# A change to a kernel

A Trainium2 kernel in raw Bass. Each change is traced through the code before it is run; then its result is given, and at the end why.

## The inputs

From the reference program:

~~~python
D_MODEL = 1024
BATCH = 1
SEQ = 256
DEPTH = 2
F32 = jnp.float32
CHUNK = 64
N_EVEN = (DEPTH + 1) // 2
N_ODD = DEPTH // 2
NORM_EPS = 1e-6
A_Q_HEADS = 8
A_KV_HEADS = 2
A_GROUP = A_Q_HEADS // A_KV_HEADS
A_HEAD_DIM = D_MODEL // 16
A_WINDOW = 128
A_WINDOW_CHUNKS = A_WINDOW // CHUNK
B_HEADS = 4
B_DK = D_MODEL // 8
B_DV = D_MODEL // 8
C_HEADS = 8
C_DK = D_MODEL // 16
C_DV = D_MODEL // 16
C_CONV = 4
D_HEADS = 4
D_DK = D_MODEL // 16
D_DV = D_MODEL // 8
ROPE_BASE = 10000.0
MOE_GROUPS = 4
MOE_EXPERTS_PER_GROUP = 8
MOE_TOP_K = 2
MOE_HIDDEN = D_MODEL // 8
EVEN_SPLITS = (A_Q_HEADS * A_HEAD_DIM, A_KV_HEADS * A_HEAD_DIM, A_KV_HEADS * A_HEAD_DIM,
               B_HEADS * B_DK, B_HEADS * B_DK, B_HEADS * B_DV, B_HEADS * B_DV)
EVEN_IN = sum(EVEN_SPLITS)
EVEN_MIX = A_Q_HEADS * A_HEAD_DIM + B_HEADS * B_DV
C_QKV = C_HEADS * (2 * C_DK + C_DV)
ODD_IN = sum(ODD_SPLITS)
ODD_MIX = C_HEADS * C_DV + D_HEADS * D_DV
~~~

The reference program's inputs, by name, type and shape:

~~~text
x: float32 [1, 256, 1024]
mix_norm: float32 [2, 1024]
moe_norm: float32 [2, 1024]
ev_w_in: float32 [1, 1024, 2816]
ev_w_out: float32 [1, 1024, 1024]
a_q_gain: float32 [1, 64]
a_k_gain: float32 [1, 64]
a_sinks: float32 [1, 8]
b_lb_logits: float32 [3, 512]
b_out_gain: float32 [1, 128]
od_w_in: float32 [1, 1024, 3600]
od_w_out: float32 [1, 1024, 1024]
c_conv_w: float32 [1, 4, 1536]
c_a_log: float32 [1, 8]
c_dt_bias: float32 [1, 8]
c_out_gain: float32 [1, 64]
d_out_gain: float32 [1, 4, 128]
d_out_bias: float32 [1, 4, 128]
moe_w_rg: float32 [2, 1024, 4]
moe_b_rg: float32 [2, 4]
moe_w_re: float32 [2, 1024, 32]
moe_b_re: float32 [2, 32]
moe_w_gate: float32 [2, 4, 8, 1024, 128]
moe_w_up: float32 [2, 4, 8, 1024, 128]
moe_w_down: float32 [2, 4, 8, 128, 1024]
~~~

## The kernel

This version passes the check below. Parts that the changes do not touch are left out, as marked.

~~~python
from contextlib import ExitStack
import numpy as np
import concourse.bass as bass
from concourse import mybir
F32 = mybir.dt.float32
F32R = mybir.dt.float32r
U8 = mybir.dt.uint8
ALU = mybir.AluOpType
ACT = mybir.ActivationFunctionType
AX = mybir.AxisListType.X
P = 128
T = 256
NT = T // P
D = 1024
KT = D // P
CH = 64
# ... lines 17 to 19 left out
G, E = 4, 8
# ... lines 21 to 24 left out
C_ID, C_TRIU, C_SLOW, C_STRIU, C_ONES, C_NEG, C_IOTA = (i * P for i in range(7))
C_DEC = 7 * P
C_COS = C_DEC + 4 * T
C_SIN = C_COS + 64
C_SEL = C_SIN + 64
# ... lines 30 to 42 stand in the diff
    c = np.zeros((P, C_END), np.float32)
    s, t = np.arange(P)[:, None], np.arange(P)[None, :]
    c[:, C_ID:C_ID + P] = s == t
# ... lines 46 to 50 left out
    c[:, C_IOTA:C_IOTA + P] = t
    tt = np.arange(T)[None, :]
# ... lines 53 to 60 left out
        c[:, C_SIN + 32 * i:C_SIN + 32 * (i + 1)] = np.sin(ang)
    c[:, C_SEL] = np.arange(P) < 64
    c[:, C_SEL + 1] = np.arange(P) >= 64
# ... lines 64 to 69 stand in the diff
    return np.stack([(s // (2 * h) == t // (2 * h)) & (s % (2 * h) < h) & (t % (2 * h) >= h)
                     for h in LEVELS], 1).astype(np.float32)
EVEN_CHUNKS = [("feat", 768, 384), ("feat", 1152, 384), ("feat", 1536, 256),
# ... lines 73 to 83 left out
def program(nc, x, mix_norm, moe_norm, ev_w_in, ev_w_out, a_q_gain, a_k_gain, a_sinks, b_lb_logits,
# ... lines 85 to 88 left out
    with ctx:
# ... lines 90 to 107 left out
        CT = sb("CT", [P, C_END])
# ... lines 109 to 111 left out
        PT = sb("PT", [P, 80])
        GP = sb("GP", [P, 2, KT])
# ... lines 114 to 125 left out
        ident = CT[:, C_ID:C_ID + P]
# ... lines 127 to 131 left out
            def take(self, name, shape, dt=F32):
                t = at(name, shape, self.at, dt)
                self.at += size(shape, dt)
                assert self.at <= self.end, (name, self.at, self.end)
                return t
# ... lines 137 to 169 left out
        TM = m.take("TM", [P, NT, 2064])
        cb = m.at
        CB = m.take("CB", [P, 12, T + 4])
# ... lines 173 to 182 left out
        UT = at("UT", [P, 3, 8, P], ht)
        XC = at("XC", [P, 2, 8, 64], ht + 4096)
        QC = at("QC", [P, 2, 8, 64], ht + 12288)
        YC = at("YC", [P, 8, NT, 64], gb)
        NTD = at("NTD", [P, 8, 384], base + NTD_SLOT * SLOT * 4)
# ... lines 188 to 197 left out
        PTR = m.take("PTR", [P, 4, T], F32R)
        YH = m.take("YH", [P, D], F32R)
        HL = at("HL", [P, NT, D], hh, F32R)
        m = Map(mix, END)
        HH = m.take("HH", [P, NT, D], F32R)
        XTRA = at("XTRA", [P, 2 * D], m.at)
# ... lines 204 to 212 stand in the diff
        HID = m.take("HID", [P, 2, P])
        HIDT = m.take("HIDT", [P, 2, P])
# ... lines 215 to 217 left out
        PS = ctx.enter_context(nc.psum_tensor("PS", [P, 8, 512], F32))
        sems = {}
        cnt = {}
        def sem(name):
            if name not in sems:
                sems[name] = ctx.enter_context(nc.semaphore(name))
            return sems[name]
        def done(ins, name, n=1):
            ins.then_inc(sem(name), n)
            cnt[name] = cnt.get(name, 0) + n
            return cnt[name]
        def linker(eng, name):
            def link(ins, also=None):
                if also is not None:
                    eng.wait_ge(sem(also), done(ins, also))
                else:
                    eng.wait_ge(sem(name), done(ins, name))
# ... lines 235 to 292 left out
        landed_value = [16 * sum(slot_at(e) == slot_at(i) for e in range(i + 1)) for i in range(len(plan))]
        GU_RING = 10
        def gate_up_raw(q, j):
            if q == QUADS:
                return SPW[:, 0:2 * D]
            s = (4 * q + j) % GU_RING
            return RAW[:, s, 0:2 * D] if s < 4 else XG[:, s - 4, :] if s < 8 else (XTRB, XTRA)[s - 8][:, :]
        def down_raw(q, j):
            return SPW[:, 2 * D:3 * D] if q == QUADS else XD[:, j, :] if q % 2 else RAW[:, j, 2 * D:3 * D]
# ... lines 302 to 312 stand in the diff
            else:
                eng.wait_ge(sem(f"dn_in{q % 2}"), 64 * ((4 - q % 2) * l + q // 2 + 1))
        @block.sync
        def _(sp):
# ... lines 317 to 320 left out
            def overflow(l):
                sp.wait_ge(sem("m_ovi"), l + 1)
                over = sp.value_load(OVI[0:1, l, 0:1], min_val=0, max_val=1)
                with sp.If(over > 0):
                    with sp.Fori(0, G * E) as e:
                        sp.wait_ge(sem(f"ov{l}_dve"), 3 * e + 3)
                        for j, w in enumerate((moe_w_gate, moe_w_up)):
# ... lines 328 to 335 left out
            def chunks_in(l, what):
                w = (w_in if what == "in" else w_out)[l]
                for c, (_, c0, n) in enumerate(CHUNKS[l] if what == "in" else OUT_CHUNKS):
                    i = slot_of[l, what, c]
                    if i == 2:
                        sp.dma_start(CT[:, P:], consts[:, P:]).then_inc(sem("ct_in"), 16)
                    s = slot_at(i)
                    if l and what == "in" and c < SLOTS:
                        sp.wait_ge(sem("dn"), downs(0, QUADS - 2))
# ... lines 345 to 347 left out
                    src = w[0, :, c0:c0 + n].rearrange("(k p) n -> p k n", p=P)
                    if i == 0:
                        sp.dma_start(raw[:, 0:2], src[:, 0:2]).then_inc(sem("first"), 16)
                        raw, src = raw[:, 2:], src[:, 2:]
                    sp.dma_start(raw, src).then_inc(sem(f"landed{s}"), 16)
            def experts_in(l):
                def load(kind, q, j, m):
                    g, e = divmod(4 * q + j, E)
                    if m < 2:
                        src = (moe_w_gate, moe_w_up)[m][l, g, e].rearrange("(p k) f -> p (k f)", p=P)
                        sp.dma_start(gate_up_raw(q, j)[:, m * D:(m + 1) * D], src).then_inc(sem(f"gu_in{q % 4}"), 16)
                    else:
                        sp.dma_start(down_raw(q, j), moe_w_down[l, g, e]).then_inc(sem(f"dn_in{q % 2}"), 16)
# ... lines 361 to 367 left out
                def gate_up_in(q):
                    sp.wait_ge(sem("gu"), gate_ups(l, q - 2))
# ... lines 370 to 372 left out
                def last_down_in():
                    q = QUADS - 1
                    sp.wait_ge(sem("dn"), downs(l, q - 2))
                    for b in range(2):
                        cs = slice(512 * b, 512 * b + 512)
                        for j in range(4):
                            g, e = divmod(4 * q + j, E)
                            sp.dma_start(down_raw(q, j)[:, cs], moe_w_down[l, g, e][:, cs]).then_inc(sem(f"last_in{b}"), 16)
                def down_in(q):
                    sp.wait_ge(sem("dn"), downs(l, q - 2))
# ... lines 383 to 486 left out
        def split_hi(act, i, j):
# ... lines 488 to 492 left out
            if plan[i][0] and i == slot_of[1, "in", 0]:
                act.wait_ge(sem("dn"), downs(0, ORDER[-1]))
# ... lines 495 to 528 left out
        def project_unit(pe, layer, what, c, j, inside=None):
# ... lines 530 to 538 left out
                for kk in range(2):
                    k = 2 * j + kk
                    for n in range(n_out):
                        bank = bank_of(layer, what, c, n)
# ... lines 543 to 562 left out
        MOV, MOF, MSL, MGS, MOG, MRS, MGR = mw(32), mw(2), mw(40), mw(10), mw(64), mw(10), mw(80)
        MHK, MHOT, MHX, MKS, MKB = mw(32), mw(32), mw(2), mw(2), mw(64)
# ... lines 565 to 570 left out
        def bc(ap, axis, shape):
            return ap.unsqueeze(axis).to_broadcast(shape)
        MSQ, GC = sm(4), sm(2 * KT)
        NH, MS, MSE, RS, MSC = sm(64), sm(2), sm(2), sm(2), sm(6)
        ASS, ARS, AMX, ASM, ADEN = sm(20), sm(20), sm(16), sm(16), sm(16)
        ARQ, ANB = sm(16), sm(16)
# ... lines 577 to 581 left out
        def rsqrt(pool, link, name, out, ss, tmp, scale, n=1, rows=slice(0, P)):
# ... lines 583 to 591 left out
        def _(pool):
# ... lines 593 to 596 left out
            def param(dst, src):
                pool.dma_start(dst, src).then_inc(sem("par_in"), 16)
# ... lines 599 to 701 left out
            cos, sin = (CT[:, c:c + 64].rearrange("p (i n) -> p i n", i=2).unsqueeze(2).to_broadcast([P, 2, 8, 32])
# ... lines 703 to 715 left out
            done(nc.gpsimd.tensor_tensor(out=SVC.rearrange("p (i n) -> p i n", i=2), in0=next(pk), in1=next(pk), op=ALU.mult),
                 "root")
# ... lines 718 to 724 stand in the diff
            for g in range(2):
                hs = slice(4 * g, 4 * g + 4)
                pool.wait_ge(sem(f"c_Y{g}"), 5)
                link(nc.gpsimd.tensor_copy(UT[CH:P, 0::2, hs, CH:P], YC[CH:P, hs, :, :].rearrange("p h i t -> p i h t")), also="c_ys")
            for n in range(4):
                pool.wait_ge(sem("sumsq"), 6 + n)
                c4 = slice(4 * n, 4 * n + 4)
# ... lines 732 to 736 left out
        def _(act):
# ... lines 738 to 751 left out
            def norm_hi(layer, kb):
                for k in (2 * kb, 2 * kb + 1):
                    act.wait_ge(sem("hT_ps"), 12 * layer + k + 1)
                    done(nc.scalar.activation(HTH[:, k, :], PS[:, NORM_BANK[k], 0:T], ACT.Copy,
                                              scale=GC[:, KT * layer + k:KT * layer + k + 1]), "hT_hi")
# ... lines 757 to 761 left out
            def evacuate(layer, c):
                kind, c0, w = CHUNKS[layer][c]
                o = outs_before[layer, "in", c]
                for n in range(NT if kind == "tok" else w // P):
                    chunk_done(act, layer, "in", c)
                    ps = PS[:, bank_of(layer, "in", c, n), :]
                    if kind == "tok":
                        dst = (TM[:, n, c0 - 1536:c0 - 1536 + w] if layer else
# ... lines 770 to 801 left out
            def router_input(l):
# ... lines 803 to 813 left out
                def gather_hi(c):
                    _, c0, w = OUT_CHUNKS[c]
                    done(nc.scalar.activation(HH[:, :, :].rearrange("p i (k q) -> p i k q", k=KT)[:, :, :, c0 // KT:(c0 + w) // KT],
                                              X[:, :, c0:c0 + w].rearrange("p i (q k) -> p i k q", k=KT), ACT.Copy), "m_hh")
# ... lines 818 to 827 left out
            def moe(l):
                act.wait_ge(sem("m_ld"), l + 1)
# ... lines 830 to 848 stand in the diff
                    act.wait_ge(sem("m_gs"), (G + 1) * l + NTH[q // 2] + 1)
                    if t >= 2:
                        act.wait_ge(sem("hid"), PARTS * l + t - 1)
                    o = 256 * (t % 2)
                    done(nc.scalar.activation(SIL[:, t % 2, :], PS[:, 0, o:o + P], ACT.Silu, scale=MRS[:, q:q + 1]), "silu")
                def hidden_T(t):
                    act.wait_ge(sem("hid_T"), PARTS * l + t + 1)
                    o = P * (t % 2)
# ... lines 857 to 875 stand in the diff
                over = act.value_load(OVI[0:1, l, 0:1], min_val=0, max_val=1)
                with act.If(over > 0):
                    act.wait_ge(sem(f"ov{l}_pe"), 1)
                    done(nc.scalar.activation(HTF[:, :, :].rearrange("p (b k) t -> p b (k t)", k=2), PS[:, 4:8, :], ACT.Copy),
                         f"ov{l}_act")
                    with act.Fori(0, G * E) as e:
                        act.wait_ge(sem(f"ov{l}_pe"), 3 * e + 2)
                        for i in range(NT):
                            ins = nc.scalar.activation(SIL[:, i, :], PS[:, 0, T * i:T * i + P], ACT.Silu, scale=RS[:, i:i + 1])
                        done(ins, f"ov{l}_act")
                        act.wait_ge(sem(f"ov{l}_pe"), 3 * e + 3)
                        done(nc.scalar.activation(HIDT[:, :, :], PS[:, 1, 0:T].rearrange("p (i n) -> p i n", i=2), ACT.Copy),
# ... lines 888 to 894 left out
            act.dma_start(CT[:, 0:P], consts[:, 0:P]).then_inc(sem("gain_in"), 16)
            act.dma_start(GR[0:2 * KT, :], mix_norm.rearrange("l (k p) -> (l k) p", p=P)).then_inc(sem("gain_in"), 16)
            norm(0)
            act.wait_ge(sem("pt_ps"), 1)
            act.wait_ge(sem("pt"), done(nc.scalar.activation(GC, PS[:, 7, 0:2 * KT], ACT.Copy), "pt"))
# ... lines 900 to 927 left out
            def k_rows():
                act.wait_ge(sem("a_T"), 3)
                done(nc.scalar.activation(KTT[:, :, :], PS[:, 4, :].rearrange("p (a t) -> p a t", a=2), ACT.Copy,
                                          scale=PT[:, 61:62]), "a_QT")
# ... lines 932 to 935 left out
            def softmax_exp(i):
                act.wait_ge(sem("a_mx"), i + 1)
                b = (4, 2)[i]
                for n in range(8):
                    c = 8 * i + n
                    nc.scalar.activation(SB[:, i, n, :], PS[:, b + n // 4, (n % 4) * P:(n % 4 + 1) * P], ACT.Exp,
                                         scale=ARQ[:, c:c + 1], bias=ANB[:, c:c + 1], accum_out=ADEN[:, c:c + 1])
# ... lines 943 to 1053 left out
            def inverse_X(g):
                act.wait_ge(sem(f"c_T{g}"), 1)
                to, ps = (a.rearrange("p n t -> p (n t)") for a in (XC[0:CH, g], PS[0:CH, g:g + 1, :]))
                done(nc.scalar.activation(to, ps, ACT.Copy), f"c_X{g}")
            def inverse_Q(g, L):
                act.wait_ge(sem(f"c_Q{g}"), L)
                to, ps = (a.rearrange("p n t -> p (n t)") for a in (QC[:, g], PS[:, 2 + g:3 + g, :]))
                if L == 6:
                    ins = nc.scalar.activation(to[CH:P], ps[CH:P], ACT.Copy)
                else:
                    h = 2 ** L
                    both = to.rearrange("p (q a c) -> p q a c", a=2, c=h)
                    src = ps[:, 0:256].rearrange("p (q c) -> p q c", c=h)
# ... lines 1067 to 1124 left out
        def _(dve):
            link = linker(dve, "dve_step")
            def tt(out, a, b, op):
                return nc.vector.tensor_tensor(out=out, in0=a, in1=b, op=op)
# ... lines 1129 to 1134 left out
            def total(out, a, op=ALU.add):
                return nc.vector.tensor_reduce(out=out, in_=a, axis=AX, op=op)
            MUL, ADD, SUB = ALU.mult, ALU.add, ALU.subtract
# ... lines 1138 to 1185 left out
            def moe(l):
# ... lines 1187 to 1208 left out
                link(tt(mine, el.rearrange("p i g e -> p i e g"), bc(oh, 2, [P, 2, E, G]), MUL))
                link(total(MES, mine.rearrange("p i e g -> p (i e) g")))
                ranks(es, 2, E, C_LOW8, 1.5, MSE_)
                four = [P, 2, G, E]
                done(tt(MSEL.rearrange("p (i g e) -> p i g e", i=2, g=G), bc(oh, 3, four), bc(se, 2, four), MUL), "m_sel")
                link(total(MMX[:, 0:2], gl, ALU.max))
                link(total(MMX[:, 2:4], es, ALU.max))
                link(tt(MEX[:, 0:8].rearrange("p (i g) -> p i g", i=2), gl, bc(MMX[:, 0:2], 2, [P, 2, G]), SUB))
                done(tt(MEX[:, 8:24].rearrange("p (i e) -> p i e", i=2), es, bc(MMX[:, 2:4], 2, [P, 2, E]), SUB), "m_ld")
                dve.wait_ge(sem("m_sel"), l + 1)
                link(ts(MKY, MSEL, -1e6, MUL, 1e6, ADD))
                gather_lo(l, 2)
                dve.wait_ge(sem("m_pos"), 2 * l + 1)
                link(tt(MKY, MKY, PS[:, 5, 64:128], ADD))
# ... lines 1223 to 1229 stand in the diff
                dve.wait_ge(sem("m_pos"), 2 * l + 2)
                iota = CT[:, C_IOTA:C_IOTA + G * E]
                link(stt(MHK, PS[:, 4, 128:160], 64.0, iota, MUL, ADD))
                link(total(MHX[:, 0:1], MHK, ALU.max))
                link(ts(MHOT, MHK, MHX[:, 0:1], ALU.is_equal))
                link(tt(MHK, MHOT, iota, MUL))
                link(total(MOF[:, 1:2], MHK))
                link(stt(MOV, MHOT, -float(SPILL), PS[:, 4, 128:160], MUL, ADD))
                link(total(MOF[:, 0:1], MOV, ALU.max))
                link(ts(MOF[:, 0:1], MOF[:, 0:1], float(CAP), ALU.is_gt))
# ... lines 1240 to 1242 left out
                link(total(MSU[:, 0:2], MEX[:, 0:8].rearrange("p (i g) -> p i g", i=2)))
                link(tt(MEX[:, 8:24], MEX[:, 8:24], MSE_, MUL))
                link(total(MSU[:, 2:4], ex))
# ... lines 1246 to 1249 left out
                link(tt(g8, ex, bc(MSU[:, 2:4], 2, [P, 2, E]), MUL))
                link(tt(MGT.rearrange("p (i g e) -> p i g e", i=2, g=G), bc(oh, 3, four), bc(g8, 2, four), MUL))
                gr = MGR.rearrange("p (i q j) -> p i q j", i=2, q=QUADS)
                nc.vector.tensor_copy(gr[:, :, :, 0:4], MGT.rearrange("p (i q j) -> p i q j", i=2, q=QUADS))
                done(nc.vector.tensor_copy(gr[:, :, :, 4:5], RS.unsqueeze(2).unsqueeze(3).to_broadcast([P, NT, QUADS, 1])), "m_gate")
                slots_of(1)
                hot = bc(MHOT, 1, [P, NT, G * E])
                kb = MKB.rearrange("p (i n) -> p i n", i=2)
                link(ts(MKB, MKY, 1e6, SUB))
# ... lines 1259 to 1268 stand in the diff
                        nc.vector.tensor_copy(MRS[:, 2 * g:2 * g + 2].unsqueeze(2), ps[:, :, 4:5])
                        link(tt(blk, ps[:, :, 0:4], bc(CT[:, C_BLK:C_BLK + 4], 1, [P, 2, 4]), MUL))
                        done(total(MGS[:, 2 * g:2 * g + 2], blk), "m_gs")
# ... lines 1272 to 1280 stand in the diff
                    if t >= 2:
                        dve.wait_ge(sem("hid_T"), PARTS * l + t - 1)
                    o = 256 * (t % 2) + P
                    done(stt(HID[:, t % 2, :], SIL[:, t % 2, :], MGS[:, q:q + 1], PS[:, 0, o:o + P], MUL, MUL), "hid")
                def add_rows():
                    for b in range(2):
                        for i in range(NT):
                            dve.wait_ge(sem("comb"), 4 * (PARTS * (l + 1) - 1) + 2 * b + i + 1)
                            xs = X[:, i, 512 * b:512 * b + 512]
# ... lines 1290 to 1310 stand in the diff
                overflow(l)
            def overflow(l):
                dve.wait_ge(sem("m_ovi"), l + 1)
                over = dve.value_load(OVI[0:1, l, 0:1], min_val=0, max_val=1)
                with dve.If(over > 0):
                    dve.wait_ge(sem("comb_x"), 4 * (l + 1))
                    mog = MOG.rearrange("p (i n) -> p i n", i=2)
                    done(stt(mog, bc(MHOT, 1, [P, NT, G * E]), -float(SPILL), MKY.rearrange("p (i n) -> p i n", i=2),
                             MUL, ADD), f"ov{l}_dve")
                    dve.wait_ge(sem(f"ov{l}_dve"), 1)
                    done(ts(MOG, MOG, float(CAP) - 0.5, ALU.is_gt), f"ov{l}_dve")
# ... lines 1322 to 1509 left out
            def conv(c):
                dve.wait_ge(sem("proj_ev"), outs_before[1, "in", c] + 3)
                for tap in range(4):
                    for b in range(3 * c, 3 * c + 3):
                        w = PT[:, tap * 12 + b:tap * 12 + b + 1]
                        src = CB[:, b, tap:tap + T]
# ... lines 1516 to 1566 left out
            def negated(g):
# ... lines 1568 to 1575 left out
                for c in range(2):
                    rows = slice(CH * c, CH * c + CH)
                    src = NTD[rows, hs, :].rearrange("p h (a t) -> p h a t", t=CH)[:, :, c::4, :]
# ... lines 1579 to 1716 left out
        def _(pe):
# ... lines 1718 to 1779 left out
            def moe(l):
                pe.wait_ge(sem("rw"), 2)
                def logits(ks):
                    for k in ks:
                        if k % 2 == 0:
                            pe.wait_ge(sem("m_ht"), 4 * l + k // 2 + 1)
                        for i in range(NT):
                            last = mm(PS[:, LOGITS[l] + i, 0:G + G * E], HTF[:, k, i * P:(i + 1) * P], RW[:, l, k, :],
                                      start=k == 0, stop=k == KT - 1)
# ... lines 1789 to 1791 left out
                done(logits(range(KT)), "m_lg")
                for _ in range(3):
                    mm(PS[:, 0, :], ident, CT[:, C_DEC:C_DEC + 512], start=True, stop=True)
                pe.wait_ge(sem("m_sel"), l + 1)
                sel = MSEL.rearrange("p (i n) -> p i n", i=2)
                mm(PS[:, 5, 64:96], CT[:, C_STRIU:C_STRIU + P], sel[:, 0], start=True, stop=True)
                mm(PS[:, 5, 96:128], CT[:, C_ONES:C_ONES + P], sel[:, 0], start=True, stop=False)
                done(mm(PS[:, 5, 96:128], CT[:, C_STRIU:C_STRIU + P], sel[:, 1], start=False, stop=True), "m_pos")
                mm(PS[:, 4, 128:160], CT[:, C_ONES:C_ONES + P], sel[:, 0], start=True, stop=False)
# ... lines 1801 to 1836 stand in the diff
                            last = mm(PS[:, 1, 300:340], PFS[:, i, :].bitcast(F32), gr[:, i, :], start=i == 0, stop=i == NT - 1)
# ... lines 1838 to 1887 stand in the diff
                gather(0, range(4))
                gate_up(0)
                gates(0)
                gather(0, range(4, 5))
                for t in range(PARTS):
# ... lines 1893 to 1895 left out
                    if t + 1 == PARTS - 1:
                        o = T * ((t + 1) % 2)
                        for _ in range(4):
                            mm(PS[:, 0, o:o + T], ident, CT[:, C_DEC:C_DEC + T], start=True, stop=True)
# ... lines 1900 to 1908 stand in the diff
                pe.wait_ge(sem("m_ovi"), l + 1)
                over = pe.value_load(OVI[0:1, l, 0:1], min_val=0, max_val=1)
                with pe.If(over > 0):
                    pe.wait_ge(sem(f"ov{l}_dve"), 3)
                    for k in range(KT):
                        for i in range(NT):
                            o = (k % 2) * T + i * P
                            for part in (HH, HL):
                                last = mm(PS[:, 4 + k // 2, o:o + P], part[:, i, k * P:(k + 1) * P].bitcast(F32), ident,
                                          start=part is HH, stop=part is HL)
                    done(last, f"ov{l}_pe")
                    pe.wait_ge(sem(f"ov{l}_act"), 1)
                    with pe.Fori(0, G * E) as e:
                        pe.wait_ge(sem(f"ov{l}_dve"), 3 * e + 4)
                        for i in range(NT):
                            for k in range(KT):
# ... lines 1925 to 1993 left out
            def scores(i):
# ... lines 1995 to 1998 left out
                for a in range(4):
                    for par, half in ((0, 0), (1, 1), (0, 1), (1, 0)):
# ... lines 2001 to 2003 left out
                        ps = PS[64 * half:64 * half + 64, b + par, a * P:(a + 1) * P]
# ... lines 2005 to 2208 left out
            def inverse_Z(g, L):
                pe.wait_ge(sem(f"c_Qs{g}"), L)
                for i, h, n in group(g):
# ... lines 2212 to 2215 left out
                    else:
                        last = mm(PS[low, 4 + g, CH * n:CH * n + CH], QC[high, g, n, :], YC[high, h, i, :], start=True, stop=True)
                done(last, f"c_Z{g}")
            def solved(i, g, rhs):
                for h in range(4 * g, 4 * g + 4):
                    hs = slice(256 * i + (h % 4) * 64, 256 * i + (h % 4) * 64 + 64)
# ... lines 2222 to 2230 stand in the diff
                pe.wait_ge(sem("c_Us"), n)
                for h in range(4 * g, 4 * g + 4):
                    last = mm(PS[:, 2 + g, (h % 4) * 64:(h % 4) * 64 + 64], NTD[:, h, P:2 * P], U[:, 0, h, :], start=True, stop=True)
# ... lines 2234 to 2317 left out
~~~

## The check

Each version is built for the chip and then run in the instruction-level simulator with its race detector on. The run must end, and the outputs must be finite and agree with the reference within bounds. A version can fail by a data race, a semaphore race, a deadlock, NaN or inf, wrong values, a read of memory that it has not written, or a refusal by the build. The simulator fills memory that was never written with NaN and refuses most reads of bytes that still belong to an earlier tile.

## Change 1, to the kernel above

~~~diff
--- before.py
+++ after.py
@@ -30,13 +30,13 @@
 C_LOW8 = C_SEL + 2
 C_LOW4 = C_LOW8 + 64
 C_BLK = C_LOW4 + 16
-C_END = C_BLK + 4
+C_SUM = C_BLK + 4
+C_END = C_SUM + P
 LEVELS = (1, 2, 4, 8, 16, 32, 64)
 CAP = 32
 QUADS = 8
 PARTS = QUADS + 1
-SPILL = 128
-SPILL_SLOT = 2
+SPILL = CAP
 NTD_SLOT = 1
 OV_DVE = 3 * G * E + 3
 def constant_table():
@@ -64,6 +64,7 @@
     c[:, C_LOW8:C_LOW8 + 64] = (np.arange(8)[None, :] < np.arange(8)[:, None]).ravel()
     c[:, C_LOW4:C_LOW4 + 16] = (np.arange(4)[None, :] < np.arange(4)[:, None]).ravel()
     c[:, C_BLK:C_BLK + 4] = np.arange(4)[None, :] == np.arange(P)[:, None] // CAP
+    c[:, C_SUM:C_SUM + P] = s % CAP == t % CAP
     return c
 def level_masks():
     s, t = np.arange(P)[:, None], np.arange(P)[None, :]
@@ -204,9 +205,10 @@
         HTF = m.take("HTF", [P, KT, T])
         JK = at("JK", [P, NT, D], m.at)
         XTRB = m.take("XTRB", [P, 2 * D])
-        GT = m.take("GT", [P, 2, KT, T])
-        PF = m.take("PF", [P, NT, 2, T], F32R)
-        PFS = m.take("PFS", [P, NT, SPILL], F32R)
+        GT = m.take("GT", [P, KT, 2 * T + SPILL])
+        PF = m.take("PF", [P, NT, 2 * T + P], F32R)
+        PFS = PF[:, :, 2 * T:]
+        GUP = m.take("GUP", [P, T])
         PTRS = m.take("PTRS", [P, T], F32R)
         YL = m.take("YL", [P, D], F32R)
         SIL = m.take("SIL", [P, 2, P])
@@ -302,11 +304,22 @@
         ORDER = [0, 1, 2, QUADS, 3, 4, 5, 6, 7]
         PLACE = {q: t for t, q in enumerate(ORDER)}
         def gate_ups(l, q):
-            return (4 * QUADS + 1) * l + 4 * PLACE[q] + (4 if q < QUADS else 1) - (3 if PLACE[q] > PLACE[QUADS] else 0)
+            return (4 * QUADS + 2) * l + 4 * PLACE[q] + (4 if q < QUADS else 2) - (2 if PLACE[q] > PLACE[QUADS] else 0)
         def downs(l, q):
             return (8 * QUADS + 2) * l + 8 * PLACE[q] + (8 if q < QUADS else 2) - (6 if PLACE[q] > PLACE[QUADS] else 0)
-        GATHER_AFTER = {0: 1, 1: G, 3: 2, 5: 3}
-        NTH = {g: n for n, g in enumerate([0] + list(GATHER_AFTER.values()))}
+        GATHER_AFTER = {0: 1, 2: 2, 5: 3}
+        NTH = {0: 0, 1: 1, G: 2, 2: 3, 3: 4}
+        FIRST_UNIT = {0: 0, 1: 5, 2: 15, 3: 20}
+        GATHER_UNITS = 25
+        def gathered_before(l, t):
+            return GATHER_UNITS * l + 5 + sum(10 if g == 1 else 5 for n, g in GATHER_AFTER.items() if n < t)
+        def gated_before(l, t):
+            return (G + 1) * l + 1 + sum(2 if g == 1 else 1 for n, g in GATHER_AFTER.items() if n < t)
+        def gathered_blocks(l, q):
+            g = q // 2 if q < QUADS else 1
+            return GATHER_UNITS * l + FIRST_UNIT[g] + (8 if g == 1 else 4)
+        def gathered_places(l, q):
+            return gathered_blocks(l, q) + (1 if q < QUADS else 2)
         def quad_landed(eng, kind, l, q):
             if kind == "gu_in":
                 eng.wait_ge(sem(f"gu_in{q % 4}"), 128 * (2 * l + q // 4 + 1))
@@ -718,7 +731,7 @@
             pool.wait_ge(sem("root"), 4)
             pool.wait_ge(sem("proj_ev"), proj_total[1])
             for i in range(NT):
-                link(nc.gpsimd.memset(UT[CH:P, 2 * i, :, 0:CH], 0.0), also="c_uz")
+                link(nc.gpsimd.memset(UT[CH:P, 2 * i, :, 0:CH], 0.0), also="c_ys")
             pool.wait_ge(sem("sumsq"), 5)
             rsqrt(pool, link, "root", DRS, DSS, DSS, 1.0 / 128)
             pool.wait_ge(sem("root"), 5)
@@ -830,19 +843,27 @@
                 done(nc.scalar.activation(MEX, MEX, ACT.Exp), "m_ex")
                 nc.scalar.activation(SIL[:, 1, 0:1], CT[:, 0:1], ACT.Silu)
                 def gathered(g, units=range(5)):
-                    w = T if g < G else SPILL
+                    o = T * (g % 2)
                     for u in units:
-                        t = 5 * ((G + 1) * l + NTH[g]) + u
+                        t = GATHER_UNITS * l + FIRST_UNIT[g] + u
                         act.wait_ge(sem("g_ps"), t + 1)
                         src = PS[:, 2 + t % 2, :]
-                        if u < 4:
-                            nc.scalar.activation(GT[:, g % 2, 2 * u, 0:w], src[:, 0:w], ACT.Copy,
+                        if g == 1 and u < 8:
+                            done(nc.scalar.activation(GT[:, u, T:], src[:, 0:T + SPILL], ACT.Copy, scale=GP[:, l, u:u + 1]), "g_ev")
+                        elif g != 1 and u < 4:
+                            nc.scalar.activation(GT[:, 2 * u, o:o + T], src[:, 0:T], ACT.Copy,
                                                  scale=GP[:, l, 2 * u:2 * u + 1])
-                            done(nc.scalar.activation(GT[:, g % 2, 2 * u + 1, 0:w], src[:, T:T + w], ACT.Copy,
+                            done(nc.scalar.activation(GT[:, 2 * u + 1, o:o + T], src[:, T:2 * T], ACT.Copy,
                                                       scale=GP[:, l, 2 * u + 1:2 * u + 2]), "g_ev")
+                        elif u == 9:
+                            done(nc.scalar.activation(PTRS[:, :], src[:, 0:T], ACT.Copy), "g_ev")
                         else:
-                            dst = PTR[:, 2 * (g % 2):2 * (g % 2) + 2, :].rearrange("p q t -> p (q t)") if g < G else PTRS[:, :]
-                            done(nc.scalar.activation(dst, src[:, 0:2 * w], ACT.Copy), "g_ev")
+                            dst = PTR[:, 2 * (g % 2):2 * (g % 2) + 2, :].rearrange("p q t -> p (q t)")
+                            done(nc.scalar.activation(dst, src[:, 0:2 * T], ACT.Copy), "g_ev")
+                def spill_parts(t):
+                    act.wait_ge(sem("gu"), gate_ups(l, QUADS) - 1)
+                    o = T * (t % 2)
+                    done(nc.scalar.activation(GUP[:, :], PS[:, 0, o:o + T], ACT.Copy), "gu_p")
                 def silu(t):
                     q = ORDER[t]
                     act.wait_ge(sem("gu"), gate_ups(l, q))
@@ -857,19 +878,28 @@
                     done(nc.scalar.activation(HIDT[:, t % 2, :], PS[:, 1, o:o + P], ACT.Copy), "hid_c")
                 def y_hi(t):
                     act.wait_ge(sem("comb"), 4 * (PARTS * l + t))
+                    if ORDER[t] == QUADS:
+                        act.wait_ge(sem("dn"), downs(l, QUADS))
+                        done(nc.scalar.activation(YH[0:2 * CAP, 0:512], PS[0:2 * CAP, 2, :], ACT.Copy), "y_hi", 2)
+                        return
                     for b in range(2):
-                        act.wait_ge(sem("dn"), downs(l, ORDER[t]) - (1 - b) * (4 if ORDER[t] < QUADS else 1))
+                        act.wait_ge(sem("dn"), downs(l, ORDER[t]) - (1 - b) * 4)
                         done(nc.scalar.activation(YH[:, 512 * b:512 * b + 512], PS[:, 2 + b, :], ACT.Copy), "y_hi")
                 gathered(0, range(4))
                 silu(0)
                 gathered(0, range(4, 5))
                 for t in range(PARTS):
                     hidden_T(t)
-                    if t + 1 < PARTS:
+                    if t + 1 == PLACE[QUADS]:
+                        spill_parts(t + 1)
+                        y_hi(t)
                         silu(t + 1)
-                    y_hi(t)
+                    else:
+                        if t + 1 < PARTS:
+                            silu(t + 1)
+                        y_hi(t)
                     if t in GATHER_AFTER:
-                        gathered(GATHER_AFTER[t])
+                        gathered(GATHER_AFTER[t], range(10 if GATHER_AFTER[t] == 1 else 5))
                 overflow(l)
             def overflow(l):
                 act.wait_ge(sem("m_ovi"), l + 1)
@@ -1223,7 +1253,8 @@
                 ky = MKY.rearrange("p (i g e) -> p i g e", i=2, g=G)
                 def slots_of(g):
                     sh = [P, NT, E, CAP]
-                    done(tt(PF[:, :, g % 2, :].rearrange("p i (e s) -> p i e s", s=CAP),
+                    o = T * (g % 2)
+                    done(tt(PF[:, :, o:o + T].rearrange("p i (e s) -> p i e s", s=CAP),
                             CT[:, C_IOTA:C_IOTA + CAP].unsqueeze(1).unsqueeze(1).to_broadcast(sh),
                             bc(ky[:, :, g, :], 3, sh), ALU.is_equal), "m_pf")
                 slots_of(0)
@@ -1259,10 +1290,12 @@
                 link(tt(kb, kb, hot, MUL))
                 link(total(MKS, kb, ALU.min))
                 link(ts(MKS, MKS, 1e6 - CAP, ADD))
-                done(tt(PFS[:, :, :], bc(CT[:, C_IOTA:C_IOTA + SPILL], 1, [P, NT, SPILL]), bc(MKS, 2, [P, NT, SPILL]),
-                        ALU.is_equal), "m_pf")
+                copies = [P, NT, P // SPILL, SPILL]
+                done(tt(PFS.rearrange("p i (a s) -> p i a s", s=SPILL),
+                        CT[:, C_IOTA:C_IOTA + SPILL].unsqueeze(1).unsqueeze(1).to_broadcast(copies),
+                        MKS.unsqueeze(2).unsqueeze(3).to_broadcast(copies), ALU.is_equal), "m_pf")
                 def gate_slots(g):
-                    dve.wait_ge(sem("m_gg"), (G + 1) * l + NTH[g] + 1)
+                    dve.wait_ge(sem("m_gg"), (G + 1) * l + NTH[G if g == 1 else g] + 1)
                     if g < G:
                         ps = PS[:, 1, 256 + 10 * g:266 + 10 * g].rearrange("p (q j) -> p q j", q=2)
                         blk = MSL[:, 0:8].rearrange("p (q j) -> p q j", q=2)
@@ -1272,9 +1305,9 @@
                     else:
                         ps = PS[:, 1, 300:340].rearrange("p (q j) -> p q j", q=QUADS)
                         nc.vector.tensor_copy(MRS[:, QUADS:PARTS], ps[:, 0, 4:5])
-                        link(tt(MSL[:, 0:32].rearrange("p (q j) -> p q j", q=QUADS), ps[:, :, 0:4],
+                        link(tt(MSL[:, 8:40].rearrange("p (q j) -> p q j", q=QUADS), ps[:, :, 0:4],
                                 MHOT.rearrange("p (q j) -> p q j", q=QUADS), MUL))
-                        done(total(MGS[:, QUADS:PARTS], MSL[:, 0:32]), "m_gs")
+                        done(total(MGS[:, QUADS:PARTS], MSL[:, 8:40]), "m_gs")
                 def hidden(t):
                     q = ORDER[t]
                     dve.wait_ge(sem("silu"), PARTS * l + t + 1)
@@ -1290,21 +1323,33 @@
                             done(tt(xs, PS[:, 4 + 2 * i + b, :], xs, ADD), "comb_x")
                 def later_slots(g):
                     dve.wait_ge(sem("m_gg"), (G + 1) * l + NTH[g - 2] + 1)
-                    dve.wait_ge(sem("g_ps"), 5 * ((G + 1) * l + NTH[g - 2]) + 5)
+                    dve.wait_ge(sem("g_ps"), gathered_places(l, 2 * (g - 2)))
                     slots_of(g)
                 def y_lo(t):
                     for b in range(2):
                         dve.wait_ge(sem("y_hi"), 2 * (PARTS * l + t) + b + 1)
                         cs = slice(512 * b, 512 * b + 512)
                         done(tt(YL[:, cs], PS[:, 2 + b, :], YH[:, cs].bitcast(F32), SUB), "y_lo")
+                def spill_lo(t):
+                    dve.wait_ge(sem("y_hi"), 2 * (PARTS * l + t) + 2)
+                    done(tt(YL[0:2 * CAP, 0:512], PS[0:2 * CAP, 2, :], YH[0:2 * CAP, 0:512].bitcast(F32), SUB), "y_lo", 2)
                 gate_slots(0)
                 hidden(0)
                 for t in range(PARTS):
-                    if t + 1 < PARTS:
+                    if t + 1 == PLACE[QUADS]:
+                        y_lo(t)
                         hidden(t + 1)
-                    y_lo(t)
+                    else:
+                        if t + 1 < PARTS:
+                            hidden(t + 1)
+                        if ORDER[t] == QUADS:
+                            spill_lo(t)
+                        else:
+                            y_lo(t)
                     if t in GATHER_AFTER:
                         gate_slots(GATHER_AFTER[t])
+                        if GATHER_AFTER[t] == 1:
+                            gate_slots(G)
                     if t in (1, 3):
                         later_slots(2 + t // 2)
                 add_rows()
@@ -1801,36 +1846,44 @@
                 done(mm(PS[:, 4, 128:160], CT[:, C_ONES:C_ONES + P], sel[:, 1], start=False, stop=True), "m_pos")
                 mm(PS[:, 0, :], ident, CT[:, C_DEC:C_DEC + 512], start=True, stop=True)
                 def gather(g, units=range(5), behind=None):
-                    pe.wait_ge(sem("m_pf"), (G + 1) * l + NTH[g] + 1)
-                    w = T if g < G else SPILL
-                    pf = PF[:, :, g % 2, :] if g < G else PFS
+                    pe.wait_ge(sem("m_pf"), (G + 1) * l + NTH[G if g == 1 else g] + 1)
+                    o = T * (g % 2)
                     for u in units:
-                        t = 5 * ((G + 1) * l + NTH[g]) + u
+                        t = GATHER_UNITS * l + FIRST_UNIT[g] + u
                         if u < 2 and behind is not None:
                             pe.wait_ge(sem("y_lo"), 2 * (PARTS * l + behind) + t % 2 + 1)
                         if t >= 2:
                             pe.wait_ge(sem("g_ev"), t - 1)
                         bank = PS[:, 2 + t % 2, :]
-                        if u < 4:
+                        if g == 1 and u < 8:
+                            for n, (part, i) in enumerate((a, i) for a in (HH, HL) for i in range(NT)):
+                                last = mm(bank[:, 0:T + SPILL], part[:, i, u * P:(u + 1) * P], PF[:, i, T:2 * T + SPILL],
+                                          start=n == 0, stop=n == 3)
+                        elif g != 1 and u < 4:
                             for kk in range(2):
                                 k = 2 * u + kk
                                 for n, (part, i) in enumerate((a, i) for a in (HH, HL) for i in range(NT)):
-                                    last = mm(bank[:, kk * T:kk * T + w], part[:, i, k * P:(k + 1) * P], pf[:, i, :],
+                                    last = mm(bank[:, kk * T:kk * T + T], part[:, i, k * P:(k + 1) * P], PF[:, i, o:o + T],
                                               start=n == 0, stop=n == 3)
+                        elif u == 9:
+                            for i in range(NT):
+                                last = nc.tensor.transpose(bank[:, i * P:(i + 1) * P], PFS[:, i, :].bitcast(F32), ident)
                         else:
-                            for qq in range(w // P):
+                            for qq in range(2):
                                 for i in range(NT):
                                     last = nc.tensor.transpose(bank[:, qq * T + i * P:qq * T + (i + 1) * P],
-                                                               pf[:, i, qq * P:(qq + 1) * P].bitcast(F32), ident)
+                                                               PF[:, i, o + qq * P:o + (qq + 1) * P].bitcast(F32), ident)
                         done(last, "g_ps")
                 def gates(g):
                     pe.wait_ge(sem("m_gate"), l + 1)
+                    pe.wait_ge(sem("m_pf"), (G + 1) * l + NTH[g] + 1)
                     gr = MGR.rearrange("p (i n) -> p i n", i=2)
                     if g < G:
                         for q in (2 * g, 2 * g + 1):
                             for i in range(NT):
                                 last = mm(PS[:, 1, 256 + 5 * q:261 + 5 * q],
-                                          PF[:, i, g % 2, P * (q % 2):P * (q % 2) + P].bitcast(F32), gr[:, i, 5 * q:5 * q + 5],
+                                          PF[:, i, T * (g % 2) + P * (q % 2):T * (g % 2) + P * (q % 2) + P].bitcast(F32),
+                                          gr[:, i, 5 * q:5 * q + 5],
                                           start=i == 0, stop=i == NT - 1)
                     else:
                         for i in range(NT):
@@ -1838,50 +1891,79 @@
                     done(last, "m_gg")
                 def gate_up(t):
                     q = ORDER[t]
-                    g, o = q // 2, P * (q % 2)
-                    pe.wait_ge(sem("g_ev"), 5 * ((G + 1) * l + NTH[g]) + 4)
+                    o = T * (q // 2 % 2) + P * (q % 2)
+                    pe.wait_ge(sem("g_ev"), gathered_blocks(l, q))
                     if q < QUADS:
                         quad_landed(pe, "gu_in", l, q)
                     else:
                         pe.wait_ge(sem("spill_in"), 48 * (l + 1))
                     if t:
                         pe.wait_ge(sem("hid"), PARTS * l + t)
+                    if q == QUADS:
+                        w = gate_up_raw(q, 0).rearrange("p (m k n) -> p k m n", m=2, k=KT)
+                        for kk in range(2):
+                            for j in range(4):
+                                last = mm(PS[CAP * j:CAP * j + CAP, 0, T * (t % 2):T * (t % 2) + T], GT[:, 2 * j + kk, 2 * T:],
+                                          w[:, 2 * j + kk], start=kk == 0, stop=kk == 1)
+                        done(last, "gu")
+                        return
                     for k in range(KT):
-                        for j in range(4 if q < QUADS else 1):
+                        for j in range(4):
                             w = gate_up_raw(q, j).rearrange("p (m k n) -> p k m n", m=2, k=KT)[:, k]
-                            s = slice(CAP * j, CAP * j + CAP) if q < QUADS else slice(0, SPILL)
-                            last = mm(PS[s, 0, T * (t % 2):T * (t % 2) + T], GT[:, g % 2, k, o + s.start:o + s.stop], w,
+                            s = slice(CAP * j, CAP * j + CAP)
+                            last = mm(PS[s, 0, T * (t % 2):T * (t % 2) + T], GT[:, k, o + s.start:o + s.stop], w,
                                       start=k == 0, stop=k == KT - 1)
                             if k == KT - 1:
                                 done(last, "gu")
+                def spill_sum(t):
+                    pe.wait_ge(sem("gu_p"), l + 1)
+                    done(mm(PS[:, 0, T * (t % 2):T * (t % 2) + T], CT[:, C_SUM:C_SUM + P], GUP[:, :], start=True, stop=True), "gu")
                 def hidden_T(t):
                     pe.wait_ge(sem("hid"), PARTS * l + t + 1)
-                    pe.wait_ge(sem("m_gs"), (G + 1) * l + 1 + sum(n < t for n in GATHER_AFTER))
+                    pe.wait_ge(sem("m_gs"), gated_before(l, t))
                     if t >= 2:
                         pe.wait_ge(sem("hid_c"), PARTS * l + t - 1)
                     done(nc.tensor.transpose(PS[:, 1, P * (t % 2):P * (t % 2) + P], HID[:, t % 2, :], ident), "hid_T")
                 def down(t):
                     q = ORDER[t]
                     pe.wait_ge(sem("hid_c"), PARTS * l + t + 1)
-                    pe.wait_ge(sem("g_ev"), 5 * ((G + 1) * l + 1 + sum(n < t for n in GATHER_AFTER)))
+                    pe.wait_ge(sem("g_ev"), gathered_before(l, t))
                     if q < QUADS - 1:
                         quad_landed(pe, "dn_in", l, q)
+                    if q == QUADS:
+                        pe.wait_ge(sem("y_lo"), 2 * (PARTS * l + t))
+                        for b in range(2):
+                            s = slice(CAP * b, CAP * b + CAP)
+                            done(mm(PS[s, 2, :], HIDT[:, t % 2, s], down_raw(q, 0)[:, 512 * b:512 * b + 512], start=True, stop=True),
+                                 "dn")
+                        return
                     for b in range(2):
                         if q == QUADS - 1:
                             pe.wait_ge(sem(f"last_in{b}"), 64 * (l + 1))
                         if t:
                             pe.wait_ge(sem("y_lo"), 2 * (PARTS * l + t - 1) + b + 1)
-                        for j in range(4 if q < QUADS else 1):
-                            s = slice(CAP * j, CAP * j + CAP) if q < QUADS else slice(0, SPILL)
+                        for j in range(4):
+                            s = slice(CAP * j, CAP * j + CAP)
                             done(mm(PS[s, 2 + b, :], HIDT[:, t % 2, s], down_raw(q, j)[:, 512 * b:512 * b + 512],
                                     start=True, stop=True), "dn")
                 def combine(t):
                     q = ORDER[t]
-                    pe.wait_ge(sem("g_ev"), 5 * ((G + 1) * l + NTH[q // 2]) + 5)
+                    pe.wait_ge(sem("g_ev"), gathered_places(l, q))
+                    if q == QUADS:
+                        pe.wait_ge(sem("y_lo"), 2 * (PARTS * l + t) + 2)
+                        for i in range(NT):
+                            for y in (YH, YL):
+                                for b in range(2):
+                                    s = slice(CAP * b, CAP * b + CAP)
+                                    last = mm(PS[:, 4 + 2 * i + b, :], PTRS[s, i * P:(i + 1) * P], y[s, 0:512],
+                                              start=False, stop=False)
+                                    if y is YL:
+                                        done(last, "comb")
+                        return
                     for b in range(2):
                         pe.wait_ge(sem("y_lo"), 2 * (PARTS * l + t) + b + 1)
                         for i in range(NT):
-                            bank, at_ = PS[:, 4 + 2 * i + b, :], (PTR[:, q % 4, :] if q < QUADS else PTRS)[:, i * P:(i + 1) * P]
+                            bank, at_ = PS[:, 4 + 2 * i + b, :], PTR[:, q % 4, i * P:(i + 1) * P]
                             mm(bank, at_, YH[:, 512 * b:512 * b + 512], start=t == 0, stop=False)
                             done(mm(bank, at_, YL[:, 512 * b:512 * b + 512], start=False, stop=t == PARTS - 1), "comb")
                 pe.wait_ge(sem("m_hl"), 3 * (l + 1))
@@ -1900,9 +1982,13 @@
                     if t + 1 < PARTS:
                         gate_up(t + 1)
                     down(t)
+                    if t + 1 == PLACE[QUADS]:
+                        spill_sum(t + 1)
                     if t in GATHER_AFTER:
                         gates(GATHER_AFTER[t])
-                        gather(GATHER_AFTER[t], behind=t)
+                        if GATHER_AFTER[t] == 1:
+                            gates(G)
+                        gather(GATHER_AFTER[t], range(10 if GATHER_AFTER[t] == 1 else 5), behind=t)
                 combine(PARTS - 1)
                 overflow(l)
             def overflow(l):
@@ -2222,9 +2308,8 @@
                     last = mm(PS[:, 2 * i + g, hs], UT[:, 2 * i, h, :], rhs[:, h, :], start=True, stop=True)
                 done(last, "c_U")
             def first_rows(g):
-                pe.wait_ge(sem("c_uz"), 2)
                 pe.wait_ge(sem("c_ul"), g + 1)
-                pe.wait_ge(sem("c_ys"), g + 1)
+                pe.wait_ge(sem("c_ys"), g + 3)
                 pe.wait_ge(sem(f"c_Y{g}"), 6)
                 solved(0, g, VB[:, 0, :, :])
             def residue(g, n):
~~~

### Trace

1. Hunks in order.
 - Constants: C_SUM is added, C_END grows by 128, SPILL goes 128 to 32, SPILL_SLOT is removed.
 - Table: C_SUM marks s%32 == t%32.
 - Buffers: GT [P,8,544], PF [P,2,640], PFS a view of PF columns 512:640, new GUP.
 - Counts: gate_ups, GATHER_AFTER, NTH, FIRST_UNIT and helpers.
 - Pool: memsets now count on c_ys.
 - ACT: gathered, spill_parts, y_hi and the loop (GT, PTR, PTRS, GUP, YH; banks 0, 2, 3).
 - DVE: slots_of, PFS, gate_slots, later_slots, spill_lo and the loop.
 - PE: gather, gates, gate_up, spill_sum, hidden_T, down, combine and the loop.
 - first_rows: waits c_ys g+3.

2. gu counts. ORDER is 0,1,2,8,3..7. Quads 0 to 2 give 12. Part 8 gives one from gate_up and one from spill_sum, so gate_ups(0,8)=12+2=14. Quad 3 gives 16+4-2=18, quad 7 gives 32+4-2=34, and a layer is 4*8+2=34. `gate_ups(l, QUADS) - 1` = 13 is the partial product. These agree.

3. Gather counts. Group 0 has units 0-4, group 1 has 5-14 (eight blocks, u=8 places, u=9 PTRS), group 2 has 15-19, group 3 has 20-24. gathered_before gives 5 at t=0, 15 at t=1 and 2, 20 at t=3 to 5, and 25 from t=6. gathered_blocks(8)=13, gathered_places(2)=14, gathered_places(8)=15. In layer 1 the parity flips (unit 25 in bank 3), but PE and ACT both use `2 + t % 2`, and the y_lo wait uses `t % 2 + 1`, the matching half.

4. Does each group get gathered in time? Group 1 at t=0 precedes gate_up(2), issued at t=1. Group 2 at t=2 precedes gate_up(5) at t=4. Group 3 at t=5 precedes gate_up(7) at t=6. GT columns 0:256 are overwritten after quads 0 and 1 were multiplied; 256:512 after quads 2 and 3 (parts 2 and 4). Both follow through g_ps from a later PE unit, and the Trainium skill's TensorE page has matmuls completing in program order.

5. PF reuse. later_slots(2) waits m_gg 1 and g_ps 5, the last readers of 0:256. later_slots(3) waits m_gg 2 and g_ps 14, which is u=8, the last reader of 256:512. u=9 reads only 512:640. m_pf order is group 0, 1, spill, 2, 3, exactly NTH plus 1; gather(1) waits for 3 because its operand `PF[:, i, T:2 * T + SPILL]` includes spill columns.

6. Could gates(G) write bank 1 while DVE reads the results of gates(1)? They are issued back to back, into 300:340 and 266:276 of one bank. gate_slots(1) waits `NTH[G if g == 1 else g] + 1` = 3, so it reads after both. The following hidden_T(1) waits m_gs gated_before=1+2=3, after both DVE reads. Before gates(1), down(0) waited hid_c, so ACT has left the bank. gates(2) at t=2 and gates(3) at t=5 follow the same pattern with m_gs 4 and 5.

7. MSL: gate_slots(1) ends in an unlinked reduce over 0:8, and gate_slots(G) writes 8:40. The regions are disjoint and MSL has 40 columns.

8. Spill gate_up(3). It waits g_ev 13 and hid 3. Outputs are PS[32j:32j+32, 0, 256:512] with kk outer and j inner. Does a start for j=1 break group j=0? The zero region is bank by written quadrant, and each j has its own quadrant, so no. GT[:, 2j+kk, 512:544] is [128,32], w[:, 2j+kk] is [128,2,128], and all eight k are covered. ACT copies all 128 partitions to GUP at gu 13. PE waits gu_p l+1, then C_SUM adds the four blocks into every block. DVE had finished part 2 in bank 0 by hid 3. silu(3) waits 14.

9. Cycle at t=2? PE: gate_up(3), down(2), spill_sum, gates(2), gather(2). ACT: hidden_T(2), spill_parts, y_hi(2), silu(3), gathered(2). DVE: y_lo(2), hidden(3), gate_slots(2). Each awaits something earlier in the others' lists: y_hi(2) needs comb 8 and down(2), and spill_sum needs spill_parts. The combine call sits in left-out lines; y_hi's comb target still matches a combine of the previous part. No cycle appears in the printed lines.

10. Replicated gates. PFS holds four copies of 32 slots, so gates(G) produces values on 128 partitions and MHOT selects the expert. silu(3) waits m_gs NTH[4]+1=3, met at t=0. MRS column 8 is written before that increment on the in-order DVE.

11. down(3): column halves b=0,1 go to partitions 0:32 and 32:64 of bank 2, using HIDT columns 32b:32b+32, identical copies. It waits y_lo 6 and g_ev 20, so bank 2 is drained of part 2 and group 2. It makes two dn increments, as downs expects. y_hi(3) waits comb 12 and every dn, reads 0:64 and increments by 2; spill_lo waits y_hi 8 and increments by 2. down(4) waits y_lo 7 and 8, both met by the jump. Is an increment of 2 legal? The Trainium skill states compute semaphores increment by 1 as a rule. `done` already takes n and passes it to then_inc, but no printed passing call uses n above 1. A residual build risk stays.

12. combine(3): K=32 at partitions 32b for PTRS and y, start partitions 0 and 32. Row tile 0 writes bank 4+2i, row tile 32 writes bank 5+2i. Could two row tiles meet in one bank, which the PSUM page forbids? b fixes both the row tile and the bank parity, so never within this part; neighbouring combines use full K=128 and overlap every row group. comb gets four increments. start=False adds to bits set at part 0. YH rows above 63 are not read. y_hi(4) waits comb 16, protecting YH.

13. Capacity: MOV subtracts 32 from the largest expert and compares with 32; MKS admits slots 32 to 63. The overflow path uses the same SPILL and CAP-0.5, so rows beyond 64 fall to it. Its GT use, if any, is left out.

14. c_ys: two linked memsets make 1 and 2, the copies 3 and 4. first_rows waits g+3, which implies both memsets since each link waits. Other c_ys waiters are not printed.

15. Space: GT+PF+PFS was 16384+4096+1024=21504; GT+PF+GUP is 17408+5120+1024=23552, plus 512 for CT. Growth is small and the total cannot be formed. CT[:, P:] is loaded to C_END, so C_SUM arrives with ct_in. SPW's placement is in left-out lines.

16. Layer 1 first use: gather(0) waits g_ev 24, gates(0) m_pf 6, GUP waits gu 34+13=47, gu_p 2. GT 256:544, PTRS and GUP are written before each read.

17. No fault follows from the printed lines. The riskiest new access is gates(G) beside the DVE read of bank 1, closed by the `NTH[G if g == 1 else g] + 1` wait. The increment by 2 and unseen space are what remains. The forecast is a pass.

Verdict before the run: it passes the check (chance of passing: 81 in 100).

### Result

The version passed the check.

## Why change 1 passed

A near version failed with a data race:

~~~text
PsumBankConflict: PSUM bank conflict (core 0): DVE READ(PS) and the earlier PE WRITE(PS) both use PSUM bank 1, partitions 0-31, and nothing orders them: the earlier instruction is PE instruction #942 and engine DVE is only synchronized with PE instructions through #940.
Prior Instruction I-3955 :  PE Matmult out=[dt.float32@PS_set+812:[[4096, 128], [1, 40]]] in=[dt.float32@MW_128_set+806:[[1024, 128], [1, 40]], dt.float32@PF_121_set+1152:[[1280, 128], [1, 128]]] start_tensor_calc=False stop_tensor_calc=True tile_size=(128, 128) tile_position=(0, 0)  update:S[m_gg]++1
[cut]
~~~

From that version to this one (the hunks that bear on the fault; 7 others are left out):

~~~diff
--- before.py
+++ after.py
@@ -1296,5 +1296,5 @@
                         MKS.unsqueeze(2).unsqueeze(3).to_broadcast(copies), ALU.is_equal), "m_pf")
                 def gate_slots(g):
-                    dve.wait_ge(sem("m_gg"), (G + 1) * l + NTH[g] + 1)
+                    dve.wait_ge(sem("m_gg"), (G + 1) * l + NTH[G if g == 1 else g] + 1)
                     if g < G:
                         ps = PS[:, 1, 256 + 10 * g:266 + 10 * g].rearrange("p (q j) -> p q j", q=2)
~~~

The tightest place is bank 1 after part 0. PE now issues `gates(1)` and `gates(G)` back to back, writing columns 266:276 and 300:340 of one bank. DVE reads both results. `NTH[G if g == 1 else g] + 1` makes `gate_slots(1)` wait for `m_gg` 3 in layer 0, so its first read follows both writes. PE's next bank 1 write, `hidden_T(1)`, waits for `m_gs` 3 through `gated_before`.

The near version had `NTH[g] + 1`, which is 2 for group 1 and is met by `gates(1)` alone. Its message fits: the write at `PS_set+812` is 512+300 with 40 columns, the output of `gates(G)`, and it carries `m_gg`. DVE was synchronized through #940, while the write was #942. The DVE read is likely the first `tensor_copy` in `gate_slots(1)`, since the message cuts it off.

Disjoint columns do not help. The Trainium skill's PSUM page and the message agree that two engines must be ordered per bank and 32-partition quadrant. On a chip the near version could raise `PSUM_COLLISION` and read wrong data (not run).

The kernel before this change issued at most one `gates` call per part, with a `m_gs` wait before the next bank 1 write.

The trace in hindsight. The forecast was right. Step 6 decided it: it asked about both `gates` writes in bank 1 and closed the question with the wait for 3, the line in which the near version differs. The recounts hold: `gate_ups` 14, 18 and 34; gather counts 15, 20 and 25; `m_gs` 3, 4 and 5; 21504 against 23552 bytes.

Step 9 relied on left-out lines for the combine call, step 13 left open the overflow path's use of GT, step 14 left open other `c_ys` waiters, and step 15 left open the space total and the placement of SPW. The pass settles these for the build and simulator, except the overflow path's use of GT, since nothing shown tells whether the checked inputs entered that branch. It also settles there the `y_hi` and `y_lo` increments of 2 doubted in step 11. It does not settle that increment on a chip (not run).

To carry over. When two matmul groups that had their own handshakes are issued back to back into one PSUM bank, check that the reader's first wait covers the last write of both, even where the columns are disjoint.
